# A change to a kernel

A Trainium2 kernel in Tile. Each change is traced through the code before it is run; then its result is given, and at the end why.

## The inputs

From the reference program:

~~~python
D_MODEL = 1024
BATCH = 1
SEQ = 512
DEPTH = 1
D_CONV = D_MODEL // 2
CONV_WIDTH = 31
GROUP_DIM = 64
N_HEADS = 8
N_KV_HEADS = 2
HEAD_DIM = 64
D_ATTN = N_HEADS * HEAD_DIM
D_KV = N_KV_HEADS * HEAD_DIM
WINDOW = 128
BLOCK = 128
D_IN = 2 * D_CONV + D_ATTN + 2 * D_KV
N_GROUPS = 4
EXPERTS_PER_GROUP = 8
N_EXPERTS = N_GROUPS * EXPERTS_PER_GROUP
TOP_K = 2
D_EXPERT = D_MODEL // 4
ALPHA = (2.0 * DEPTH) ** 0.25
BETA = (8.0 * DEPTH) ** -0.25
EPS = 1e-5
NEG_INF = -1e30
kernel_name = "hymba_conformer_swa_sink_hmoe_deepnorm_adaln"
_drawn_inputs = setup_inputs
def setup_inputs(seed: int = 0) -> dict:
    key = jax.random.key(seed)
    ks = jax.random.split(key, 32)
    L, D = DEPTH, D_MODEL
    nrm = lambda k, shp, s: jax.random.normal(k, shp, jnp.float32) * s
    col_scale = jnp.concatenate([
        jnp.full((2 * D_CONV,), BETA), jnp.ones((D_ATTN + D_KV,)), jnp.full((D_KV,), BETA)])
    return {
        "x": nrm(ks[0], (BATCH, SEQ, D), 1.0),
        "c": nrm(ks[1], (BATCH, D), 1.0),
        "w_ada": nrm(ks[2], (L, D, 6 * D), 0.5 * D ** -0.5),
        "b_ada": nrm(ks[3], (L, 6 * D), 0.02),
        "w_in": nrm(ks[4], (L, D, D_IN), D ** -0.5) * col_scale,
        "b_in": nrm(ks[5], (L, D_IN), 0.02),
        "conv_w": nrm(ks[6], (L, CONV_WIDTH, D_CONV), CONV_WIDTH ** -0.5),
        "conv_b": nrm(ks[7], (L, D_CONV), 0.02),
        "conv_ln_g": 1.0 + nrm(ks[8], (L, D_CONV), 0.02),
        "conv_ln_b": nrm(ks[9], (L, D_CONV), 0.02),
        "conv_out_g": 1.0 + nrm(ks[10], (L, D_CONV), 0.02),
        "sinks": nrm(ks[11], (L, N_HEADS), 0.5),
        "attn_out_g": 1.0 + nrm(ks[12], (L, D_ATTN), 0.02),
        "w_out": nrm(ks[13], (L, D_CONV + D_ATTN, D), (D_CONV + D_ATTN) ** -0.5 * BETA),
        "b_out": nrm(ks[14], (L, D), 0.02),
        "ln1_g": 1.0 + nrm(ks[15], (L, D), 0.02),
        "ln1_b": nrm(ks[16], (L, D), 0.02),
        "w_router_group": nrm(ks[17], (L, D, N_GROUPS), D ** -0.5),
        "b_router_group": nrm(ks[18], (L, N_GROUPS), 0.01),
        "w_router_expert": nrm(ks[19], (L, D, N_EXPERTS), D ** -0.5),
        "b_router_expert": nrm(ks[20], (L, N_EXPERTS), 0.01),
        "w_gate": nrm(ks[21], (L, N_EXPERTS, D, D_EXPERT), D ** -0.5 * BETA),
        "w_up": nrm(ks[22], (L, N_EXPERTS, D, D_EXPERT), D ** -0.5 * BETA),
        "w_down": nrm(ks[23], (L, N_EXPERTS, D_EXPERT, D), D_EXPERT ** -0.5 * BETA),
        "ln2_g": 1.0 + nrm(ks[24], (L, D), 0.02),
        "ln2_b": nrm(ks[25], (L, D), 0.02),
    }
def setup_inputs(seed=0):
    import zlib
    import numpy as np
    out = dict(_drawn_inputs(seed))
    spreads = {}
    factors = {'b_ada': 4.806,
     'b_in': 5.545,
     'conv_b': 7.882,
     'conv_ln_g': 8.0,
     'conv_ln_b': 8.0,
     'conv_out_g': 8.0,
     'sinks': 8.0,
     'attn_out_g': 8.0,
     'b_out': 8.0,
     'ln1_g': 2.848,
     'ln1_b': 2.85,
     'w_router_group': 4.556,
     'b_router_group': 8.0,
     'w_router_expert': 4.519,
     'b_router_expert': 8.0,
     'w_gate': 4.15,
     'w_up': 3.991,
     'w_down': 4.012,
     'ln2_g': 2.859,
     'ln2_b': 2.806}
    for name, (base, spread) in spreads.items():
        noise = np.random.default_rng([zlib.crc32(name.encode()), seed]).standard_normal(out[name].shape)
        drawn = base * np.exp(spread * noise) if base else spread * noise
        out[name] = __import__('jax').numpy.asarray(drawn.astype(out[name].dtype))
    for name, factor in factors.items():
        out[name] = (out[name] * factor).astype(out[name].dtype)
    return out
~~~

## The kernel

This version passes the check below. Parts that the changes do not touch are left out, as marked.

~~~python
from contextlib import ExitStack
import concourse.bass as bass
import concourse.tile as tile
from concourse import mybir
from concourse.masks import make_identity
from concourse._compat import with_exitstack
F32 = mybir.dt.float32
F32R = mybir.dt.float32r
BF = mybir.dt.bfloat16
I32 = mybir.dt.int32
U32 = mybir.dt.uint32
AF = mybir.ActivationFunctionType
ALU = mybir.AluOpType
ET = mybir.EngineType
AX = mybir.AxisListType
P = 128
SEQ = 512
D = 1024
NB = 4
KD = 8
NE = 32
FE = 256
DC = 512
TAPS = 31
# ... lines 25 to 29 left out
def hymba_block(ctx, tc, x, c, w_ada, b_ada, w_in, b_in, conv_w, conv_b, conv_ln_g, conv_ln_b,
                conv_out_g, sinks, attn_out_g, w_out, b_out, ln1_g, ln1_b, w_rg, b_rg, w_re, b_re,
                w_gate, w_up, w_down, ln2_g, ln2_b, out, dbg=None):
    nc = tc.nc
    x, out = x[0], out[0]
    w_ada, b_ada, w_in, w_out = w_ada[0], b_ada[0], w_in[0], w_out[0]
    w_gate, w_up, w_down = w_gate[0], w_up[0], w_down[0]
# ... lines 37 to 42 stand in the diff
    ps = pool("ps", space=bass.MemoryType.PSUM)
    mid = ExitStack()
    pm_ = mid.enter_context(tc.tile_pool(name="mid", bufs=1))
    p1 = ExitStack()
# ... lines 47 to 64 stand in the diff
    def stage_rows(key, src, n):
        r = nrow[0]
        rows[key] = r
        nrow[0] += n
        S.dma_start(stg[r:r + n, :], src)
    stage_rows("c", c[0].rearrange("(k p) -> k p", p=P), 8)
    xacc = cst.tile([P, NB, D], F32, name="xacc")
    for b in range(NB):
        nc.sync.dma_start(xacc[:, b, :], x[b * P:(b + 1) * P, :])
    stage_rows("bu", b_in[0, 0:1024].rearrange("(k p) -> k p", p=P), 8)
    stage_rows("bkv", b_in[0, 1536:1792].rearrange("(k p) -> k p", p=P), 2)
    stage_rows("cb", conv_b[0].rearrange("(k p) -> k p", p=P), 4)
    stage_rows("cg", conv_ln_g[0].rearrange("(k p) -> k p", p=P), 4)
    stage_rows("cbb", conv_ln_b[0].rearrange("(k p) -> k p", p=P), 4)
    stage_rows("cog", conv_out_g[0].rearrange("(k p) -> k p", p=P), 4)
    stage_rows("bo", b_out[0].rearrange("(k p) -> k p", p=P), 8)
    for key, src in (("bq", b_in[0, 1024:1536]), ("ag", attn_out_g[0])):
        r = nrow[0]
        rows[key] = r
        nrow[0] += 4
# ... lines 85 to 91 stand in the diff
    brb = cst.tile([P, 36], F32, name="brb")
    S.dma_start(brb[:, 0:4], bcast(b_rg[0], P))
    S.dma_start(brb[:, 4:36], bcast(b_re[0], P))
    wr = cst.tile([P, KD, 36], F32, name="wr")
    S.dma_start(wr[:, :, 0:4], w_rg[0].rearrange("(p k) g -> p k g", k=KD))
    S.dma_start(wr[:, :, 4:36], w_re[0].rearrange("(p k) g -> p k g", k=KD))
    l1g = cst.tile([P, KD], F32, name="l1g")
    S.dma_start(l1g, ln1_g[0].rearrange("(p k) -> p k", k=KD))
    l1b = cst.tile([P, KD], F32, name="l1b")
    S.dma_start(l1b, ln1_b[0].rearrange("(p k) -> p k", k=KD))
    ident = cst.tile([P, P], F32, name="ident")
    make_identity(nc, ident)
    identb = cst.tile([P, P], BF, name="identb")
    G.tensor_copy(identb, ident)
    bd = cst.tile([P, P], F32, name="bd")
    V.memset(bd, 0.0)
    V.memset(bd[0:64, 0:64], 1.0 / 64)
    V.memset(bd[64:128, 64:128], 1.0 / 64)
    on512 = cst.tile([P, P], F32, name="on512")
    V.memset(on512, 1.0 / DC)
    onesb = cst.tile([P, P], BF, name="onesb")
    V.memset(onesb, 1.0)
# ... lines 114 to 120 stand in the diff
    G.affine_select(out=maskf[:, 128:256], in_=maskf[:, 128:256], pattern=[[-1, P]],
                    compare_op=ALU.is_ge, fill=BIGN, base=0, channel_multiplier=1)
    maskb = cst.tile([P, 256], BF, name="maskb")
    G.tensor_copy(maskb, maskf)
    iota1 = cst.tile([P, 512], F32, name="iota1")
    G.iota(iota1, pattern=[[1, 512]], base=1, channel_multiplier=0, allow_small_or_imprecise_dtypes=True)
    tokc = cst.tile([P, NB], F32, name="tokc")
    G.iota(tokc, pattern=[[P, NB]], base=1, channel_multiplier=1, allow_small_or_imprecise_dtypes=True)
    epst = cst.tile([P, 1], F32, name="epst")
    V.memset(epst, EPS)
    mhalf = cst.tile([P, 1], F32, name="mhalf")
    V.memset(mhalf, -0.5)
    tp = pstp("tp_stg")
    T.transpose(tp[:, :P], stg, ident)
    col = cst.tile([P, P], F32, name="col")
    V.tensor_copy(col, tp[:, :P])
    def C(key, i=0):
        r = rows[key] + i
        return col[:, r:r + 1]
    sil = cst.tile([P, KD], F32, name="sil")
    S.activation(sil, col[:, 0:KD], AF.Silu)
    crep = cst.tile([P, KD, 32], F32, name="crep")
    V.tensor_copy(crep, sil[:, :, None].to_broadcast([P, KD, 32]))
    cw = cst.tile([P, NB, 32], F32, name="cw")
    tp = pstp("tp_cw")
    for g in range(4):
        T.transpose(tp[:, g * 32:g * 32 + TAPS], cws[:, g * P:(g + 1) * P], ident[:TAPS, :TAPS])
    V.tensor_copy(cw[:, :, 0:TAPS], tp[:, :P].rearrange("p (g t) -> p g t", t=32)[:, :, 0:TAPS])
    xT = ph.tile([P, KD, SEQ], F32, tag="b16", name="xT", bufs=1)
    for k in range(KD):
        tp = pstp("tp_x")
        for b in range(NB):
# ... lines 153 to 162 stand in the diff
            for j in range(4):
                T.matmul(acc[j * 32:(j + 1) * 32, :], crep[:, k, :], ck[:, j * 512:(j + 1) * 512],
                         start=k == 0, stop=k == KD - 1, tile_position=(0, j * 32))
            if k < KD - 1:
                yield None
        V.tensor_add(ms, acc, ms)
        yield ms
    def to_col(ms):
        tp = pstp("tp_ms")
        for q in range(4):
            T.transpose(tp[:, q * P:(q + 1) * P], ms[:, q * P:(q + 1) * P], ident)
        return tp.rearrange("p (q j r) -> p j q r", q=4, j=4)[:, :, :, 0]
    ms = list(ada(0))[-1]
    mc = to_col(ms)
    sh1 = cst.tile([P, KD], F32, name="sh1")
    sc1 = cst.tile([P, KD], F32, name="sc1")
    V.tensor_copy(sh1.rearrange("p (j q) -> p j q", j=2), mc[:, 0:2, :])
# ... lines 180 to 214 stand in the diff
    Bc = cst.tile([P, KD], F32, name="Bc")
    flat = modd.rearrange("s j n -> s (j n)")
    def later():
        for ms in ada(1):
# ... lines 219 to 233 stand in the diff
        V.tensor_add(Bc, Bc, sh2)
        Bb = w4("Bb").rearrange("p (k t) -> p k t", k=KD)
        V.tensor_copy(Bb, Bc[:, :, None].to_broadcast([P, KD, P]))
        pl = pstp("tp_rb")
        for k in range(KD):
            T.matmul(pl[:, 0:36], Bb[:, k, :], wr[:, k, :], start=k == 0, stop=k == KD - 1)
        V.tensor_add(brb, brb, pl[:, 0:36])
        V.tensor_mul(wr, wr, Gc[:, :, None].to_broadcast([P, KD, 36]))
    lat = later()
    def step(n):
        for _ in range(n):
            next(lat, None)
# ... lines 246 to 292 stand in the diff
        S.activation(rt, rt, AF.Exp, scale=-0.5)
# ... lines 294 to 398 stand in the diff
    for b in range(NB):
        V.scalar_tensor_tensor(xacc[:, b, :], xacc[:, b, :], ALPHA, row["bo"], op0=ALU.mult, op1=ALU.add)
    wo = []
    for o in range(4):
        ck = chunk(f"wo{o}").rearrange("p (k c) -> p k c", k=2)
        if o < 2:
            nc.sync.dma_start(ck, w_out[o * 256:(o + 1) * 256, :].rearrange("(k p) c -> p k c", p=P))
        else:
            wv = w_out[512:1024, :].rearrange("(s j c) n -> s c j n", s=2, j=4)
# ... lines 408 to 435 stand in the diff
        G.tensor_tensor(rst, ve, mhalf, op=ALU.pow)
        nmr = small("nmr", 1)
        V.scalar_tensor_tensor(nmr, mv[:, 0:1], -1.0, rst, op0=ALU.mult, op1=ALU.mult)
# ... lines 439 to 454 stand in the diff
        lg = small("lg", 36)
        V.tensor_add(lg, pl[:, 0:36], brb)
        V.tensor_copy(gtl[:, 0:4], lg[:, 0:4])
        g8 = small("g8", 8)
        V.max(out=g8, in_=gtl)
        gi = small("gi", 8, U32)
        V.max_index(gi, g8, gtl)
        gf = small("gf", 1)
        V.tensor_copy(gf, gi[:, 0:1])
        ng = small("ng", 1)
# ... lines 465 to 476 left out
        V.max(out=e8, in_=em)
# ... lines 478 to 484 left out
        es2 = small("es2", 1)
        S.activation(ee, e8[:, 0:2], AF.Exp, bias=ne, accum_out=es2)
        den = small("den", 1)
        V.tensor_mul(den, es2, gs)
        rden = small("rden", 1)
        V.reciprocal(rden, den)
        w2 = small("w2", 2)
        V.tensor_scalar(w2, ee, rden, None, op0=ALU.mult)
        E = small("E", 64)
        for k in range(2):
# ... lines 495 to 500 stand in the diff
                     skip_group_check=True)
        rk = small("rk", 2)
        rscr = small("rscr", 32)
        for k in range(2):
            V.scalar_tensor_tensor(rscr, E[:, k * 32:(k + 1) * 32], 1.0, prk[:, b * 32:(b + 1) * 32],
                                   op0=ALU.mult, op1=ALU.mult, accum_out=rk[:, k:k + 1])
        for k in range(2):
            Ek = E[:, k * 32:(k + 1) * 32]
            L = ph.tile([P, P], F32R, tag="L", name="L", bufs=2)
            V.tensor_scalar(L[:, 0:32], Ek, tokc[:, b:b + 1], None, op0=ALU.mult)
            V.tensor_scalar(L[:, 32:64], Ek, w2[:, k:k + 1], None, op0=ALU.mult)
# ... lines 512 to 520 stand in the diff
    V.tensor_copy(cnt, prk[:, 256:288])
    tab = cst.tile([P, 544], F32, name="tab")
    V.memset(tab[:, 512:544], 0.0)
    V.tensor_copy(tab[:, 0:512], ptab)
    NS = 8 + 4 * 32
    tk = cst.tile([P, NS], F32, name="tk")
    gt = cst.tile([P, NS], F32, name="gt")
    psl = pstp("tp_sl")
    idv = ident.rearrange("p (a j q) -> p a j q", a=4, j=4)
    for j in range(4):
        T.matmul(psl[j * 32:(j + 1) * 32, 0:32], tab[:, 0:32], idv[:, :, j, :], start=True, stop=True,
                 tile_position=(0, j * 32))
    bsl = cst.tile([P, 32], F32, name="bsl")
    V.tensor_copy(bsl, psl[:, 0:32])
    V.tensor_copy(tk[:, 0:8], bsl[:, 0:8])
    V.tensor_add(gt[:, 0:8], bsl[:, 8:16], bsl[:, 16:24])
# ... lines 537 to 543 stand in the diff
    ixa = cst.tile([P, NS], F32, name="ixa")
    V.tensor_scalar(ixa, tk, 0.0, NOSLOT, op0=ALU.is_equal, op1=ALU.mult)
    idx = cst.tile([P, NS], I32, name="idx")
    V.scalar_tensor_tensor(idx, tk, -1.0, ixa, op0=ALU.add, op1=ALU.add)
    if "xhd" in dbg:
        nc.sync.dma_start(dbg["xhd"], xhd)
        nc.sync.dma_start(dbg["x1d"].rearrange("(b p) n -> p b n", p=P), xacc)
        nc.sync.dma_start(dbg["tk"], tk)
        nc.sync.dma_start(dbg["gt"], gt)
        nc.sync.dma_start(dbg["cnt"], cnt)
# ... lines 554 to 560 stand in the diff
        G.memset(t, 0.0)
# ... lines 562 to 587 stand in the diff
                             bounds_check=SEQ - 1, oob_is_err=False)
    def to_xt(xg, nm):
        xt = mo.tile([P, KD, P], F32, tag="xt" + nm, name="xt" + nm, bufs=1)
        for hf in range(2):
            tp = pstp("tp_g")
            for q in range(4):
                T.transpose(tp[:, q * P:(q + 1) * P], xg[:, (4 * hf + q) * P:(4 * hf + q + 1) * P], ident)
            for q in range(4):
                k = 4 * hf + q
                if q % 2:
                    V.tensor_scalar(xt[:, k, :], tp[:, q * P:(q + 1) * P], Gc[:, k:k + 1], Bc[:, k:k + 1],
                                    op0=ALU.mult, op1=ALU.add)
                else:
                    S.activation(xt[:, k, :], tp[:, q * P:(q + 1) * P], AF.Identity, bias=Bc[:, k:k + 1],
# ... lines 602 to 608 stand in the diff
                         start=k == 0, stop=k == KD - 1, tile_position=(0, c0))
        sg = mo.tile([P, FE], F32, tag="sg", name="sg" + nm, bufs=2)
        S.activation(sg, gu[:, 0:FE], AF.Silu)
        a = mo.tile([P, FE], F32, tag="a", name="a" + nm, bufs=2)
        V.tensor_mul(a, sg, gu[:, FE:2 * FE])
        return a
    def down(slot, a, parts, nm):
        oh = mo.tile([P, SEQ], F32R, tag="oh" + nm, name="oh" + nm, bufs=1)
        V.tensor_scalar(oh, iota1, tk[:, slot:slot + 1], None, op0=ALU.is_equal)
        tp = pstp("tp_a")
        for q in range(2):
            T.transpose(tp[:, q * P:(q + 1) * P], a[:, q * P:(q + 1) * P], ident)
        at = mo.tile([P, 2, P], F32, tag="at", name="at" + nm, bufs=2)
        V.tensor_copy(at.rearrange("p k t -> p (k t)"), tp[:, 0:256])
        yh = mo.tile([P, D], F32R, tag="yh" + nm, name="yh" + nm, bufs=1)
# ... lines 624 to 630 stand in the diff
                             tile_position=(0, c0))
            yg = mo.tile([P, 512], F32, tag="yg", name="yg", bufs=2)
            V.scalar_tensor_tensor(yg, py, gt[:, slot:slot + 1], g2r[:, fs], op0=ALU.mult, op1=ALU.mult)
            S.activation(yh[:, fs], yg, AF.Copy)
            V.tensor_sub(yl[:, fs], yg, yh[:, fs].bitcast(F32))
        return oh, yh, yl
    def combine(oh, yh, yl):
# ... lines 638 to 654 stand in the diff
            gather(8 + e, xgb[2 + j])
        if q < 7:
            gather(q + 1, xgb[(q + 1) % 2])
        a = gate_up(xt, parts, "b")
        if pend:
# ... lines 660 to 666 stand in the diff
                               skip_runtime_bounds_check_because="counts of 512 tokens")
            def more(i, j=j, e=e, n=n):
                with tc.If(n > 32 + P * i):
# ... lines 670 to 672 left out
                    ax = gate_up(to_xt(xgb[2 + j], "x"), [(0, P, w[e])], "x")
                    combine(*down(slot, ax, [(0, P, w[e])], "x"))
# ... lines 675 to 680 stand in the diff
        S.dma_start(rows2[:, i, :], bcast(src, P))
    for b in range(NB):
        t = xacc[:, b, :]
        st = mo.tile([P, 12], F32, tag="stf", name="stf", bufs=2)
        for hf in range(2):
            V.bn_stats(st[:, hf * 6:(hf + 1) * 6], t[:, hf * 512:(hf + 1) * 512])
        mv = mo.tile([P, 2], F32, tag="mvf", name="mvf", bufs=2)
        V.bn_aggr(mv, st)
        ve = mo.tile([P, 1], F32, tag="vef", name="vef", bufs=2)
        V.tensor_scalar(ve, mv[:, 1:2], EPS, None, op0=ALU.add)
        rst = mo.tile([P, 1], F32, tag="rstf", name="rstf", bufs=2)
        G.tensor_tensor(rst, ve, mhalf, op=ALU.pow)
        nmr = mo.tile([P, 1], F32, tag="nmrf", name="nmrf", bufs=2)
        V.scalar_tensor_tensor(nmr, mv[:, 0:1], -1.0, rst, op0=ALU.mult, op1=ALU.mult)
        S.activation(t, t, AF.Identity, bias=nmr, scale=rst)
        V.tensor_mul(t, t, rows2[:, 0, :])
        V.tensor_add(t, t, rows2[:, 1, :])
# ... lines 698 to 705 stand in the diff
_OUTS = [((1, 512, 1024), 'float32')]
def kernel(**inputs):
# ... lines 708 to 712 left out
    for name in _INS:
        a = _np.ascontiguousarray(inputs[name])
        arrays[f"in_{name}_dram"] = a
        args.append(nc.dram_tensor(f"in_{name}_dram", a.shape, mybir.dt.from_np(a.dtype), kind="ExternalInput").ap())
    for i, (shape, dtype) in enumerate(_OUTS):
        dt = mybir.dt.from_np(_np.dtype(dtype))
        args.append(nc.dram_tensor(f"out_{i}_dram", shape, dt, kind="ExternalOutput").ap())
# ... lines 720 to 723 left out
~~~

## The check

Each version is built for the chip and then run in the instruction-level simulator with its race detector on. The run must end, and the outputs must be finite and agree with the reference within bounds. A version can fail by a data race, a semaphore race, a deadlock, NaN or inf, wrong values, a read of memory that it has not written, or a refusal by the build. The simulator fills memory that was never written with NaN and refuses most reads of bytes that still belong to an earlier tile. Tile gives a tile its slot at its first write; tiles of one tag take their slots in the order in which the code first writes them, while other ready work may be reordered; a deadlock over slots is found when the kernel is built.

## Change 1, to the kernel above

~~~diff
--- before.py
+++ after.py
@@ -37,6 +37,7 @@
     dbg = dbg or {}
     def pool(name, bufs=1, **kw):
         return ctx.enter_context(tc.tile_pool(name=name, bufs=bufs, **kw))
+    ctx.enter_context(tc.manual_schedule())
     cst = pool("cst")
     ringA = pool("ringA", NRA)
     dram = pool("dram", space=bass.MemoryType.DRAM)
@@ -47,18 +48,22 @@
     ph = p1.enter_context(tc.tile_pool(name="ph", bufs=1, side="right"))
     inp = ExitStack()
     pi = inp.enter_context(tc.tile_pool(name="inp", bufs=1, side="right"))
-    def psmm(name):
-        return ps.tile([P, 512], F32, tag="mm", name=name, bufs=6)
+    def psA(name):
+        return ps.tile([P, 512], F32, tag="A", name=name, bufs=4)
+    def psB(name):
+        return ps.tile([P, 512], F32, tag="B", name=name, bufs=2)
     def pstp(name):
         return ps.tile([P, 512], F32, tag="tp", name=name, bufs=2)
     def w4(name, dt=F32):
         return ph.tile([P, D], dt, tag="w4", name=name, bufs=4)
+    def k2(name, dt=F32):
+        return ph.tile([P, 512], dt, tag="k2", name=name, bufs=3)
     def bcast(ap, n):
         return bass.AP(tensor=ap.tensor, offset=ap.offset, ap=[[0, n]] + [list(a) for a in ap.ap])
     V, S, T, G = nc.vector, nc.scalar, nc.tensor, nc.gpsimd
     def chunk(name):
         return ringA.tile([P, 2048], F32, tag="ck", name=name)
-    stg = ph.tile([P, P], F32, name="stg")
+    stg = k2("stg")[:, 0:P]
     V.memset(stg, 0.0)
     rows = {}
     nrow = [0]
@@ -85,7 +90,7 @@
         sv = src.rearrange("(s j c) -> s j c", s=2, j=4)
         for s in range(2):
             S.dma_start(stg[r:r + 4, s * 64:(s + 1) * 64], sv[s])
-    cws = ph.tile([TAPS, DC], F32, name="cws")
+    cws = k2("cws")[0:TAPS, :]
     S.dma_start(cws, conv_w[0])
     sinkb = cst.tile([P, 8], F32, name="sinkb")
     S.dma_start(sinkb, bcast(sinks[0], P))
@@ -114,7 +119,7 @@
     triu = cst.tile([P, P], BF, name="triu")
     G.affine_select(out=triu, in_=onesb, pattern=[[1, P]], compare_op=ALU.is_gt, fill=0.0,
                     base=0, channel_multiplier=-1)
-    maskf = ph.tile([P, 256], F32, name="maskf")
+    maskf = k2("maskf")[:, 0:256]
     V.memset(maskf, 0.0)
     G.affine_select(out=maskf[:, 0:128], in_=maskf[:, 0:128], pattern=[[1, P]],
                     compare_op=ALU.is_gt, fill=BIGN, base=0, channel_multiplier=-1)
@@ -153,10 +158,10 @@
             T.transpose(tp[:, b * P:(b + 1) * P], xacc[:, b, k * P:(k + 1) * P], ident)
         (V.tensor_copy if k % 2 else S.copy)(xT[:, k, :], tp)
     def ada(s):
-        acc = psmm(f"ada{s}")
-        ms = ph.tile([P, 512], F32, tag="ms", name=f"ms{s}", bufs=2)
+        acc = psB(f"ada{s}")
+        ms = k2(f"ms{s}")
         for j in range(4):
-            S.dma_start(ms[j * 32:(j + 1) * 32, :], bcast(b_ada[s * 2048 + j * 512:s * 2048 + (j + 1) * 512], 32))
+            (S if s == 0 else G).dma_start(ms[j * 32:(j + 1) * 32, :], bcast(b_ada[s * 2048 + j * 512:s * 2048 + (j + 1) * 512], 32))
         for k in range(KD):
             ck = chunk(f"wa{s}_{k}")
             nc.sync.dma_start(ck, w_ada[k * P:(k + 1) * P, s * 2048:(s + 1) * 2048])
@@ -180,35 +185,31 @@
     V.tensor_scalar(sc1.rearrange("p (j q) -> p j q", j=2), mc[:, 2:4, :], 1.0, None, op0=ALU.add)
     hh = pi.tile([P, KD, SEQ], F32R, name="hh")
     hl = pi.tile([P, KD, SEQ], F32R, name="hl")
-    for k in range(KD):
-        S.activation(hh[:, k, :], xT[:, k, :], AF.Identity, bias=sh1[:, k:k + 1], scale=sc1[:, k:k + 1])
-        V.tensor_scalar(xT[:, k, :], xT[:, k, :], sc1[:, k:k + 1], sh1[:, k:k + 1],
-                        op0=ALU.mult, op1=ALU.add)
-        V.tensor_sub(hl[:, k, :], xT[:, k, :], hh[:, k, :].bitcast(F32))
-    def split(srcs, nm):
-        hi = w4("whi" + nm, F32R).rearrange("p (k c) -> p k c", k=KD)
-        lo = w4("wlo" + nm, F32R).rearrange("p (k c) -> p k c", k=KD)
+    def make_h(ks):
+        for k in ks:
+            S.activation(hh[:, k, :], xT[:, k, :], AF.Identity, bias=sh1[:, k:k + 1], scale=sc1[:, k:k + 1])
+            V.tensor_scalar(xT[:, k, :], xT[:, k, :], sc1[:, k:k + 1], sh1[:, k:k + 1],
+                            op0=ALU.mult, op1=ALU.add)
+            V.tensor_sub(hl[:, k, :], xT[:, k, :], hh[:, k, :].bitcast(F32))
+    def load_in(name, c0, c1=None):
+        ck = chunk(name).rearrange("p (k c) -> p k c", k=KD)
+        if c1 is None:
+            nc.sync.dma_start(ck, w_in[:, c0:c0 + 256].rearrange("(k p) c -> p k c", p=P))
+        else:
+            for s, c in enumerate((c0, c1)):
+                nc.sync.dma_start(ck[:, :, s * P:(s + 1) * P], w_in[:, c:c + P].rearrange("(k p) c -> p k c", p=P))
+        return ck
+    def split(srcs, nm, halves=(0, 1), got=None):
+        hi, lo = got or [w4(n + nm, F32R).rearrange("p (k c) -> p k c", k=KD) for n in ("whi", "wlo")]
         w = P // len(srcs)
-        for a in range(2):
+        for a in halves:
             for i, src in enumerate(srcs):
                 ks, cs = slice(4 * a, 4 * a + 4), slice(i * w, (i + 1) * w)
                 S.activation(hi[:, ks, cs], src[:, ks, :], AF.Copy)
                 V.tensor_sub(lo[:, ks, cs], src[:, ks, :], hi[:, ks, cs].bitcast(F32))
         return hi, lo
-    def mm3(acc, hi, lo, ah, al, ks=range(KD)):
-        ks = list(ks)
-        for i, k in enumerate(ks):
-            T.matmul(acc, hi[:, k, :], ah(k), start=i == 0, stop=False)
-            T.matmul(acc, hi[:, k, :], al(k), start=False, stop=False)
-            T.matmul(acc, lo[:, k, :], ah(k), start=False, stop=i == len(ks) - 1)
-    def proj(srcs, nm):
-        hi, lo = split(srcs, nm)
-        acc = psmm(nm)
-        mm3(acc, hi, lo, lambda k: hh[:, k, :], lambda k: hl[:, k, :])
-        return acc
     modd = dram.tile([2, 4, 512], F32, name="modd")
     g1 = cst.tile([P, KD], F32, name="g1")
-    gbo = cst.tile([P, KD], F32, name="gbo")
     sh2 = cst.tile([P, KD], F32, name="sh2")
     sc2 = cst.tile([P, KD], F32, name="sc2")
     Gc = cst.tile([P, KD], F32, name="Gc")
@@ -219,15 +220,15 @@
             yield
         mc = to_col(ms)
         V.tensor_copy(g1.rearrange("p (j q) -> p j q", j=2), mc[:, 0:2, :])
-        V.tensor_mul(gbo, g1, col[:, rows["bo"]:rows["bo"] + 8])
         for j in range(4):
-            S.dma_start(modd[0, j:j + 1, :], ms[j * 32:j * 32 + 1, :])
+            G.dma_start(modd[0, j:j + 1, :], ms[j * 32:j * 32 + 1, :])
         for ms in ada(2):
             yield
         for j in range(4):
-            S.dma_start(modd[1, j:j + 1, :], ms[j * 32:j * 32 + 1, :])
-        S.dma_start(sh2, flat[0, 1024:2048].rearrange("(p k) -> p k", k=KD))
-        S.dma_start(sc2, flat[1, 0:1024].rearrange("(p k) -> p k", k=KD))
+            G.dma_start(modd[1, j:j + 1, :], ms[j * 32:j * 32 + 1, :])
+        G.dma_start(sh2, flat[0, 1024:2048].rearrange("(p k) -> p k", k=KD))
+        G.dma_start(sc2, flat[1, 0:1024].rearrange("(p k) -> p k", k=KD))
+    def router_weights():
         V.tensor_scalar(sc2, sc2, 1.0, None, op0=ALU.add)
         V.tensor_mul(Gc, l1g, sc2)
         V.tensor_mul(Bc, l1b, sc2)
@@ -246,47 +247,104 @@
     vp = pm_.tile([P, 4, 30 + SEQ], F32, name="vp")
     V.memset(vp[:, :, 0:30], 0.0)
     y = ph.tile([P, KD, SEQ], F32, tag="b16", name="y", bufs=1)
-    for g in range(4):
-        ck = chunk(f"wu{g}").rearrange("p (k c) -> p k c", k=KD)
-        for s in range(2):
-            nc.sync.dma_start(ck[:, :, s * P:(s + 1) * P],
-                              w_in[:, s * DC + g * P:s * DC + (g + 1) * P].rearrange("(k p) c -> p k c", p=P))
-        pa = proj([ck[:, :, 0:P]], "pa")
-        pb = proj([ck[:, :, P:2 * P]], "pb")
-        sg = pm_.tile([P, 512], F32, tag="sg", name="sg", bufs=2)
-        S.activation(sg, pb, AF.Sigmoid, bias=C("bu", 4 + g))
-        V.scalar_tensor_tensor(vp[:, g, 30:], pa, C("bu", g), sg, op0=ALU.add, op1=ALU.mult)
-        step(2)
     qT = y[:, 4:8, :]
     kz = pm_.tile([P, 2, SEQ], F32, name="kz")
-    V.memset(kz, 0.0)
+    G.memset(kz, 0.0)
     vt = pm_.tile([P, NB, P], F32, name="vt")
-    cq = []
-    for s in range(2):
-        ck = chunk(f"wq{s}").rearrange("p (k c) -> p k c", k=KD)
-        nc.sync.dma_start(ck, w_in[:, 1024 + s * 256:1024 + (s + 1) * 256].rearrange("(k p) c -> p k c", p=P))
-        cq.append(ck)
-        step(2)
+    vtaps, ptaps = [], []
+    def conv_group(g):
+        yps = []
+        def v0():
+            V.tensor_scalar(y[:, g, :], vp[:, g, 0:SEQ], cw[:, g, 0:1], C("cb", g), op0=ALU.mult, op1=ALU.add)
+        def v(j):
+            V.scalar_tensor_tensor(y[:, g, :], vp[:, g, j:j + SEQ], cw[:, g, j:j + 1], y[:, g, :],
+                                   op0=ALU.mult, op1=ALU.add)
+        def p0():
+            if g >= 2:
+                merges.pop(0)()
+            yps.append(pm_.tile([P, SEQ], F32, tag="yp", name="yp", bufs=2))
+            S.activation(yps[0], vp[:, g, 1:1 + SEQ], AF.Copy, scale=cw[:, g, 1:2])
+        def p(j):
+            t = pm_.tile([P, SEQ], F32, tag="yt", name="yt", bufs=2)
+            S.activation(t, vp[:, g, j:j + SEQ], AF.Copy, scale=cw[:, g, j:j + 1])
+            G.tensor_tensor(yps[0], yps[0], t, op=ALU.add)
+        vtaps.append(v0)
+        ptaps.append(p0)
+        for j in range(2, TAPS):
+            if j <= NPT:
+                ptaps.append(lambda j=j: p(j))
+            else:
+                vtaps.append(lambda j=j: v(j))
+        return lambda: V.tensor_add(y[:, g, :], y[:, g, :], yps[0])
+    merges = []
+    def fill(nv, np_):
+        for lst, n in ((vtaps, nv), (ptaps, np_)):
+            for _ in range(min(n, len(lst))):
+                lst.pop(0)()
+    units, cks = [], {}
+    def u_src(g, half):
+        if half == 0:
+            cks["u", g] = load_in(f"wu{g}", g * P, DC + g * P)
+        return [cks["u", g][:, :, half * P:(half + 1) * P]]
+    def q_src(j):
+        if j == 0:
+            for s in range(2):
+                cks["q", s] = load_in(f"wq{s}", 1024 + s * 256)
+        return [cks["q", s][:, :, j * 64:(j + 1) * 64] for s in range(2)]
+    def kv_src(half):
+        if half == 0:
+            cks["kv"] = load_in("wkv", 1536)
+        return [cks["kv"][:, :, half * P:(half + 1) * P]]
+    held = {}
+    def post_ua(g, acc):
+        held["ua"] = acc
+    def post_ub(g, acc):
+        sg = pm_.tile([P, 512], F32, tag="sg", name="sg", bufs=2)
+        S.activation(sg, acc, AF.Sigmoid, bias=C("bu", 4 + g))
+        V.scalar_tensor_tensor(vp[:, g, 30:], held["ua"], C("bu", g), sg, op0=ALU.add, op1=ALU.mult)
+        merges.append(conv_group(g))
+    def post_q(j, acc):
+        S.activation(qT[:, j, :], acc, AF.Identity, bias=C("bq", j))
+    def post_k(acc):
+        S.activation(kz[0:64, 0, :], acc[0:64, :], AF.Identity, bias=C("bkv", 0)[0:64])
+        S.activation(kz[64:128, 1, :], acc[64:128, :], AF.Identity, bias=C("bkv", 0)[64:128])
+    def post_v(acc):
+        vT = pm_.tile([P, 512], F32, tag="sg", name="vT", bufs=2)
+        S.activation(vT, acc, AF.Identity, bias=C("bkv", 1))
+        tp = pstp("tp_v")
+        for b in range(NB):
+            T.transpose(tp[:, b * P:(b + 1) * P], vT[:, b * P:(b + 1) * P], ident)
+        V.tensor_copy(vt.rearrange("p b c -> p (b c)"), tp)
+    for g in range(4):
+        units.append((f"u{g}a", lambda g=g: u_src(g, 0), lambda a, g=g: post_ua(g, a)))
+        units.append((f"u{g}b", lambda g=g: u_src(g, 1), lambda a, g=g: post_ub(g, a)))
     for j in range(4):
-        acc = proj([ck[:, :, j * 64:(j + 1) * 64] for ck in cq], f"pq{j}")
-        S.activation(qT[:, j, :], acc, AF.Identity, bias=C("bq", j))
-    ck = chunk("wkv").rearrange("p (k c) -> p k c", k=KD)
-    nc.sync.dma_start(ck, w_in[:, 1536:1792].rearrange("(k p) c -> p k c", p=P))
-    acc = proj([ck[:, :, 0:P]], "pk")
-    S.activation(kz[0:64, 0, :], acc[0:64, :], AF.Identity, bias=C("bkv", 0)[0:64])
-    S.activation(kz[64:128, 1, :], acc[64:128, :], AF.Identity, bias=C("bkv", 0)[64:128])
-    acc = proj([ck[:, :, P:2 * P]], "pvv")
-    vT = pm_.tile([P, 512], F32, tag="sg", name="vT", bufs=2)
-    S.activation(vT, acc, AF.Identity, bias=C("bkv", 1))
-    tp = pstp("tp_v")
-    for b in range(NB):
-        T.transpose(tp[:, b * P:(b + 1) * P], vT[:, b * P:(b + 1) * P], ident)
-    V.tensor_copy(vt.rearrange("p b c -> p (b c)"), tp)
+        units.append((f"q{j}", lambda j=j: q_src(j), lambda a, j=j: post_q(j, a)))
+    units.append(("k", lambda: kv_src(0), post_k))
+    units.append(("v", lambda: kv_src(1), post_v))
+    make_h(range(0, 4))
+    cur = split(units[0][1](), units[0][0])
+    make_h(range(4, 8))
+    for i, (nm, src, post) in enumerate(units):
+        nxt = split(units[i + 1][1](), units[i + 1][0]) if i + 1 < len(units) else None
+        acc = psA(nm)
+        hi, lo = cur
+        for k in range(KD):
+            T.matmul(acc, hi[:, k, :], hh[:, k, :], start=k == 0, stop=False)
+            T.matmul(acc, hi[:, k, :], hl[:, k, :], start=False, stop=False)
+            T.matmul(acc, lo[:, k, :], hh[:, k, :], start=False, stop=k == KD - 1)
+            if k == 3 and i:
+                step(1 if i < 12 else 3)
+        post(acc)
+        fill(5, 3)
+        cur = nxt
     step(16)
     inp.close()
     att = ExitStack()
     pa_ = att.enter_context(tc.tile_pool(name="att", bufs=1, side="right", reuse_waits="tile"))
     yA = qT
+    def exp_table():
+        S.preload_act_table_set("natural_log_exp_and_others")
     def rstd(pm, nm):
         rt = pa_.tile([P, 512], F32, tag="t2", name=nm, bufs=4)
         S.activation(rt, pm, AF.Ln, bias=epst)
@@ -294,105 +352,143 @@
         return rt
     sinkj = cst.tile([P, 8], F32, name="sinkj")
     V.tensor_copy(sinkj.rearrange("p (j s) -> p j s", s=2), sinkb.rearrange("p (s j) -> p j s", s=2))
-    for b in range(NB):
+    st_ = {}
+    def scores(b):
         k0 = 0 if b else 1
-        nk = 2 - k0
         lo_key = (b - 1 + k0) * P
-        ex = pa_.tile([P, 4, 2, 256], F32, tag="ex", name="ex", bufs=2)
-        mx = pa_.tile([P, 8], F32, tag="mx", name="mx", bufs=2)
         sp = []
         for j in range(4):
-            sc = psmm("sc").rearrange("p (s n) -> p s n", s=2)
-            for s in range(2):
-                T.matmul(sc[:, s, k0 * P:], identb, maskb[:, k0 * P:], start=s == 0, stop=False,
-                         skip_group_check=True)
+            sc = psA("sc").rearrange("p (s n) -> p s n", s=2)
+            mb = maskb[:, None, k0 * P:].to_broadcast([P, 2, 256 - k0 * P])
+            T.matmul(sc[:, :, k0 * P:], identb, mb, start=True, stop=False, skip_group_check=True)
             T.matmul(sc[:, :, k0 * P:], qT[:, j, b * P:(b + 1) * P], kz[:, :, lo_key:(b + 1) * P],
                      start=False, stop=True, skip_group_check=True)
-            V.tensor_reduce(mx[:, 2 * j:2 * j + 2], sc[:, :, k0 * P:], axis=AX.X, op=ALU.max)
             sp.append(sc)
-        m = pa_.tile([P, 8], F32, tag="m", name="m", bufs=2)
-        V.scalar_tensor_tensor(m, mx, 0.125, sinkj, op0=ALU.mult, op1=ALU.max)
+        st_[b] = sp
+    def soft(b):
+        k0 = 0 if b else 1
+        sp = st_[b]
+        ex = pa_.tile([P, 4, 2, 256], F32, tag="ex", name="ex", bufs=2)
         nm = pa_.tile([P, 8], F32, tag="nm", name="nm", bufs=2)
-        V.tensor_scalar(nm, m, -1.0, None, op0=ALU.mult)
         es = pa_.tile([P, 8], F32, tag="es", name="es", bufs=2)
-        V.tensor_sub(es, sinkj, m)
-        S.activation(es, es, AF.Exp)
         rs = pa_.tile([P, 8], F32, tag="rs", name="rs", bufs=2)
-        for j in range(4):
-            for s in range(2):
-                i = 2 * j + s
-                S.activation(ex[:, j, s, k0 * P:], sp[j][:, s, k0 * P:], AF.Exp, bias=nm[:, i:i + 1], scale=0.125,
-                             accum_out=rs[:, i:i + 1])
-        V.tensor_add(rs, rs, es)
-        V.reciprocal(rs, rs)
-        for j in range(4):
-            for s in range(2):
-                i = 2 * j + s
-                V.tensor_scalar(ex[:, j, s, k0 * P:], ex[:, j, s, k0 * P:], rs[:, i:i + 1], None, op0=ALU.mult)
-        po = psmm("po")
+        for h in range(2):
+            hs = slice(4 * h, 4 * h + 4)
+            for j in (2 * h, 2 * h + 1):
+                V.tensor_reduce(nm[:, 2 * j:2 * j + 2], sp[j][:, :, k0 * P:], axis=AX.X, op=ALU.max)
+            V.scalar_tensor_tensor(nm[:, hs], nm[:, hs], 0.125, sinkj[:, hs], op0=ALU.mult, op1=ALU.max)
+            V.tensor_sub(es[:, hs], sinkj[:, hs], nm[:, hs])
+            V.tensor_scalar(nm[:, hs], nm[:, hs], -1.0, None, op0=ALU.mult)
+            for j in (2 * h, 2 * h + 1):
+                for s in range(2):
+                    i = 2 * j + s
+                    S.activation(ex[:, j, s, k0 * P:], sp[j][:, s, k0 * P:], AF.Exp, bias=nm[:, i:i + 1],
+                                 scale=0.125, accum_out=rs[:, i:i + 1])
+            S.activation(es[:, hs], es[:, hs], AF.Exp)
+        for h in range(2):
+            hs = slice(4 * h, 4 * h + 4)
+            V.tensor_add(rs[:, hs], rs[:, hs], es[:, hs])
+            V.reciprocal(rs[:, hs], rs[:, hs])
+            for j in (2 * h, 2 * h + 1):
+                for s in range(2):
+                    i = 2 * j + s
+                    V.tensor_scalar(ex[:, j, s, k0 * P:], ex[:, j, s, k0 * P:], rs[:, i:i + 1], None, op0=ALU.mult)
+        st_[b] = ex
+    def values(b):
+        k0 = 0 if b else 1
+        ex = st_[b]
+        pts = {}
         for kt in range(k0, 2):
             for s in range(2):
                 tp = pstp("tp_p")
                 for j in range(4):
                     T.transpose(tp[:, j * P:(j + 1) * P], ex[:, j, s, kt * P:(kt + 1) * P], ident)
-                pT = pa_.tile([P, 512], F32, tag="pT", name="pT", bufs=2)
-                S.copy(pT, tp)
-                T.matmul(po[s * 64:(s + 1) * 64, :], vt[:, b - 1 + kt, s * 64:(s + 1) * 64], pT,
+                pT = pa_.tile([P, 512], F32, tag="pT", name="pT", bufs=4)
+                (V.tensor_copy if s else S.copy)(pT, tp)
+                pts[kt, s] = pT
+        po = psB("po")
+        for kt in range(k0, 2):
+            for s in range(2):
+                T.matmul(po[s * 64:(s + 1) * 64, :], vt[:, b - 1 + kt, s * 64:(s + 1) * 64], pts[kt, s],
                          start=kt == k0, stop=kt == 1, tile_position=(0, s * 64))
         sq = pa_.tile([P, 512], F32, tag="t2", name="sqa", bufs=4)
         S.activation(sq, po, AF.Square)
-        pm = psmm("pm")
+        st_[b] = po, sq
+    def att_rms(b):
+        po, sq = st_[b]
+        pm = psB("pm")
         T.matmul(pm, bd, sq, start=True, stop=True)
         rt = rstd(pm, "rta")
         V.tensor_mul(yA[:, :, b * P:(b + 1) * P], po.rearrange("p (j t) -> p j t", j=4),
                      rt.rearrange("p (j t) -> p j t", j=4))
+    def conv_ln():
+        pm = psB("lnm")
+        for g in range(4):
+            T.matmul(pm, on512, y[:, g, :], start=g == 0, stop=g == 3)
+        sqs = []
+        for g in range(4):
+            V.tensor_sub(y[:, g, :], y[:, g, :], pm)
+            sq = pa_.tile([P, 512], F32, tag="t2", name="sqc", bufs=4)
+            S.activation(sq, y[:, g, :], AF.Square)
+            sqs.append(sq)
+        return sqs
+    def conv_ln2(sqs):
+        pv = psB("lnv")
+        for g in range(4):
+            T.matmul(pv, on512, sqs[g], start=g == 0, stop=g == 3)
+        rc = rstd(pv, "rc")
+        for g in range(4):
+            V.tensor_mul(y[:, g, :], y[:, g, :], rc)
+        for g in range(4):
+            S.activation(y[:, g, :], y[:, g, :], AF.Silu, bias=C("cbb", g), scale=C("cg", g))
+    def conv_rms():
+        for g in range(4):
+            sq = pa_.tile([P, 512], F32, tag="t2", name="sqr", bufs=4)
+            S.activation(sq, y[:, g, :], AF.Square)
+            pm = psB("rm")
+            T.matmul(pm, bd, sq, start=True, stop=True)
+            rt = rstd(pm, "rtr")
+            V.scalar_tensor_tensor(y[:, g, :], y[:, g, :], C("cog", g), rt, op0=ALU.mult, op1=ALU.mult)
+    exp_table()
+    scores(0)
+    fill(8, 8)
+    soft(0)
+    scores(1)
+    values(0)
+    fill(8, 8)
+    soft(1)
+    att_rms(0)
+    fill(99, 99)
+    for m in merges:
+        m()
+    scores(2)
+    values(1)
+    soft(2)
+    att_rms(1)
+    router_weights()
+    sqs = conv_ln()
+    scores(3)
+    values(2)
+    soft(3)
+    att_rms(2)
+    conv_ln2(sqs)
+    exp_table()
+    values(3)
+    att_rms(3)
+    conv_rms()
     for j in range(4):
         V.tensor_scalar(yA[:, j, :], yA[:, j, :], C("ag", j), None, op0=ALU.mult)
-    for g in range(4):
-        V.tensor_scalar(y[:, g, :], vp[:, g, 0:SEQ], cw[:, g, 0:1], C("cb", g), op0=ALU.mult, op1=ALU.add)
-        yp = pm_.tile([P, SEQ], F32, tag="yp", name="yp", bufs=1)
-        S.activation(yp, vp[:, g, 1:1 + SEQ], AF.Copy, scale=cw[:, g, 1:2])
-        for j in range(2, TAPS):
-            if j <= NPT:
-                t = pm_.tile([P, SEQ], F32, tag="yt", name="yt", bufs=2)
-                S.activation(t, vp[:, g, j:j + SEQ], AF.Copy, scale=cw[:, g, j:j + 1])
-                G.tensor_tensor(yp, yp, t, op=ALU.add)
-            else:
-                V.scalar_tensor_tensor(y[:, g, :], vp[:, g, j:j + SEQ], cw[:, g, j:j + 1], y[:, g, :],
-                                       op0=ALU.mult, op1=ALU.add)
-        V.tensor_add(y[:, g, :], y[:, g, :], yp)
-    pm = psmm("lnm")
-    for g in range(4):
-        T.matmul(pm, on512, y[:, g, :], start=g == 0, stop=g == 3)
-    pv = psmm("lnv")
-    for g in range(4):
-        V.tensor_sub(y[:, g, :], y[:, g, :], pm)
-        sq = pa_.tile([P, 512], F32, tag="t2", name="sqc", bufs=4)
-        S.activation(sq, y[:, g, :], AF.Square)
-        T.matmul(pv, on512, sq, start=g == 0, stop=g == 3)
-    rc = rstd(pv, "rc")
-    for g in range(4):
-        V.tensor_mul(y[:, g, :], y[:, g, :], rc)
-    for g in range(4):
-        S.activation(y[:, g, :], y[:, g, :], AF.Silu, bias=C("cbb", g), scale=C("cg", g))
-    for g in range(4):
-        sq = pa_.tile([P, 512], F32, tag="t2", name="sqr", bufs=4)
-        S.activation(sq, y[:, g, :], AF.Square)
-        pm = psmm("rm")
-        T.matmul(pm, bd, sq, start=True, stop=True)
-        rt = rstd(pm, "rtr")
-        V.scalar_tensor_tensor(y[:, g, :], y[:, g, :], C("cog", g), rt, op0=ALU.mult, op1=ALU.mult)
     if "yc" in dbg:
         nc.sync.dma_start(dbg["yc"], y)
     mid.close()
+    att.close()
     ringB = pool("ringB", NRB, reuse_waits="tile")
-    att.close()
     rws = ExitStack()
     pr = rws.enter_context(tc.tile_pool(name="rows", bufs=1, side="right", reuse_waits="tile"))
     row = {}
     for nm_, src in (("g1", flat[0, 0:1024]), ("bo", b_out[0]), ("lg", ln1_g[0]), ("lb", ln1_b[0])):
         row[nm_] = pr.tile([P, D], F32, name="r" + nm_)
-        S.dma_start(row[nm_], bcast(src, P))
+        G.dma_start(row[nm_], bcast(src, P))
     G.tensor_tensor(row["bo"], row["bo"], row["g1"], op=ALU.mult)
     G.tensor_scalar(row["lg"], row["lg"], ALPHA, None, op0=ALU.mult)
     G.tensor_scalar(row["lb"], row["lb"], ALPHA, None, op0=ALU.mult)
@@ -408,28 +504,58 @@
             for s in range(2):
                 nc.sync.dma_start(ck[s * 64:(s + 1) * 64], wv[s][:, 2 * (o - 2):2 * (o - 1), :])
         wo += [ck[:, 0, :], ck[:, 1, :]]
+    seq = [ringA] * 4 + [ringB] * NRB + [ringA] * (NRA - 4)
+    NR = len(seq)
+    nck = [0]
+    W = {}
+    def echunk(name):
+        r = seq[nck[0] % NR]
+        nck[0] += 1
+        return r.tile([P, 2048], F32, tag="ck", name=name)
+    def load_gu(e, a):
+        t = echunk(f"gu{e}_{a}").rearrange("p (m k f) -> p m k f", m=2, k=4)
+        for m, w in enumerate((w_gate, w_up)):
+            nc.sync.dma_start(t[:, m], w[e].rearrange("(p k) f -> p k f", k=KD)[:, 4 * a:4 * a + 4, :])
+        W[e, a] = t
+    def load_dn(e):
+        t = echunk(f"dn{e}").rearrange("p (k n) -> p k n", k=2)
+        nc.sync.dma_start(t, w_down[e].rearrange("(k p) n -> p k n", p=P))
+        W[e, 2] = t
+    loads = []
+    for q in range(8):
+        es = [8 * j + q for j in range(4)]
+        loads += [lambda e=e, a=a: load_gu(e, a) for e in es for a in range(2)]
+        loads += [lambda e=e: load_dn(e) for e in es]
+    def emit_loads(upto):
+        while loads and nck[0] < upto:
+            loads.pop(0)()
+    emit_loads(NR)
     xhd = dram.tile([SEQ, D], F32, name="xhd")
-    ptab = ps.tile([P, 512], F32, tag="mm", name="ptab", bufs=6)
-    prk = ps.tile([P, 512], F32, tag="mm", name="prk", bufs=6)
+    ptab = psB("ptab")
+    prk = psB("prk")
     Aall = cst.tile([P, NB, 36], BF, name="Aall")
     gtl = cst.tile([P, 8], F32, name="gtl")
     V.memset(gtl, -3e38)
     def small(nm, n, dt=F32):
         return ph.tile([P, n], dt, tag="s_" + nm, name=nm, bufs=2)
-    for b in range(NB):
-        t = xacc[:, b, :]
-        st = small("st", 12)
-        for hf in range(2):
+    sx = {}
+    def oproj(b, hf):
+            t = xacc[:, b, :]
+            if hf == 0:
+                sx[b, "st"] = small("st", 12)
+            st = sx[b, "st"]
             fs = slice(hf * 512, (hf + 1) * 512)
-            po = psmm("po")
+            po = psA("po")
             for i, k in enumerate([4, 5, 6, 7, 0, 1, 2, 3]):
                 T.matmul(po, y[:, k, b * P:(b + 1) * P], wo[k][:, fs], start=i == 0, stop=i == KD - 1)
-            tm = ph.tile([P, 512], F32, tag="tm", name="tm", bufs=2)
+            tm = k2("tm")
             V.tensor_mul(tm, po, row["g1"][:, fs])
             V.tensor_add(t[:, fs], t[:, fs], tm)
             V.bn_stats(st[:, hf * 6:(hf + 1) * 6], t[:, fs])
+    def norm1(b):
+        t = xacc[:, b, :]
         mv = small("mv", 2)
-        V.bn_aggr(mv, st)
+        V.bn_aggr(mv, sx[b, "st"])
         ve = small("ve", 1)
         V.tensor_scalar(ve, mv[:, 1:2], EPS, None, op0=ALU.add)
         rst = small("rst", 1)
@@ -439,16 +565,22 @@
         xh = w4("xh")
         xhv = xh.rearrange("t (k p) -> t p k", p=P)
         S.activation(xhv, t.rearrange("t (p k) -> t p k", k=KD), AF.Identity, bias=nmr, scale=rst)
-        nc.sync.dma_start(xhd[b * P:(b + 1) * P, :], xh)
+        S.dma_start(xhd[b * P:(b + 1) * P, :], xh)
         tv = t.rearrange("t (p k) -> t p k", k=KD)
         G.tensor_tensor(tv, xhv, row["lg"].rearrange("t (p k) -> t p k", k=KD), op=ALU.mult)
         G.tensor_tensor(t, t, row["lb"], op=ALU.add)
+        sx[b, "xh"] = xh
+    def xh_t(b):
+        xh = sx[b, "xh"]
         xhT = w4("xhT").rearrange("p (k t) -> p k t", k=KD)
         for hf in range(2):
             tp = pstp("tp_h")
             for q in range(4):
                 T.transpose(tp[:, q * P:(q + 1) * P], xh[:, (4 * hf + q) * P:(4 * hf + q + 1) * P], ident)
             (V.tensor_copy if hf else S.copy)(xhT[:, 4 * hf:4 * hf + 4, :].rearrange("p k t -> p (k t)"), tp)
+        sx[b, "xhT"] = xhT
+    def route(b):
+        xhT = sx[b, "xhT"]
         pl = pstp("tp_l")
         for k in range(KD):
             T.matmul(pl[:, 0:36], xhT[:, k, :], wr[:, k, :], start=k == 0, stop=k == KD - 1)
@@ -495,6 +627,9 @@
             V.tensor_scalar(E[:, k * 32:(k + 1) * 32], iota1[:, 0:32], -1.0, ef[:, k:k + 1],
                             op0=ALU.add, op1=ALU.is_equal)
         V.tensor_add(Aall[:, b, 0:32], E[:, 0:32], E[:, 32:64])
+        sx[b, "E"], sx[b, "w2"] = E, w2
+    def table(b):
+        E, w2 = sx[b, "E"], sx[b, "w2"]
         T.matmul(prk[:, b * 32:(b + 1) * 32], triu, Aall[:, b, 0:32], start=True, stop=b == 0, skip_group_check=True)
         for bb in range(b):
             T.matmul(prk[:, b * 32:(b + 1) * 32], onesb, Aall[:, bb, 0:32], start=False, stop=bb == b - 1,
@@ -512,9 +647,23 @@
             V.scalar_tensor_tensor(L[:, 64:96], Ek, w2[:, k:k + 1], L[:, 32:64].bitcast(F32),
                                    op0=ALU.mult, op1=ALU.subtract)
             V.tensor_copy(L[:, 96:128], Ek)
-            R = ph.tile([P, 512], F32R, tag="R", name="R", bufs=2)
+            R = k2("R", F32R)
             V.tensor_scalar(R, iota1, -1.0, rk[:, k:k + 1], op0=ALU.add, op1=ALU.is_equal)
             T.matmul(ptab, L, R, start=b == 0 and k == 0, stop=b == NB - 1 and k == 1, skip_group_check=True)
+    for b in range(NB):
+        oproj(b, 0)
+        if b > 1:
+            table(b - 2)
+        if b:
+            xh_t(b - 1)
+        oproj(b, 1)
+        norm1(b)
+        if b:
+            route(b - 1)
+    table(2)
+    xh_t(3)
+    route(3)
+    table(3)
     for b in range(NB):
         T.matmul(prk[:, 256:288], onesb, Aall[:, b, 0:32], start=b == 0, stop=b == NB - 1, skip_group_check=True)
     cnt = cst.tile([P, 32], I32, name="cnt")
@@ -537,7 +686,7 @@
     psx = pstp("tp_sx")
     for j in range(4):
         T.transpose(psx[:, j * P:(j + 1) * P], tab[:, 32 + j * P:32 + (j + 1) * P], ident)
-    xsl = ph.tile([P, 4, 4, 32], F32, name="xsl")
+    xsl = k2("xsl").rearrange("p (j a e) -> p j a e", j=4, a=4)
     V.tensor_copy(xsl.rearrange("p j a e -> p (j a e)"), psx)
     V.tensor_copy(tk[:, 8:NS].rearrange("p (j e) -> p j e", j=4), xsl[:, :, 0, :])
     V.tensor_add(gt[:, 8:NS].rearrange("p (j e) -> p j e", j=4), xsl[:, :, 1, :], xsl[:, :, 2, :])
@@ -554,7 +703,6 @@
     rws.close()
     p1.close()
     mo = pool("mo", side="right", reuse_waits="tile")
-    ringC = pool("ringC", NRC, side="right", reuse_waits="tile")
     xgb = []
     for i in range(6):
         t = mo.tile([P, D], F32, name=f"xg{i}")
@@ -562,26 +710,6 @@
         xgb.append(t)
     g2r = mo.tile([P, D], F32, name="g2r")
     S.dma_start(g2r, bcast(flat[1, 1024:2048], P))
-    nck = [0]
-    def echunk(name):
-        n = nck[0] % (NRA + NRB + NRC)
-        nck[0] += 1
-        r = ringA if n < NRA else ringB if n < NRA + NRB else ringC
-        return r.tile([P, 2048], F32, tag="ck", name=name)
-    def load_quad(q):
-        es = [8 * j + q for j in range(4)]
-        W = {}
-        for e in es:
-            for a in range(2):
-                t = echunk(f"gu{e}_{a}").rearrange("p (m k f) -> p m k f", m=2, k=4)
-                for m, w in enumerate((w_gate, w_up)):
-                    nc.sync.dma_start(t[:, m], w[e].rearrange("(p k) f -> p k f", k=KD)[:, 4 * a:4 * a + 4, :])
-                W[e, a] = t
-        for e in es:
-            t = echunk(f"dn{e}").rearrange("p (k n) -> p k n", k=2)
-            nc.sync.dma_start(t, w_down[e].rearrange("(k p) n -> p k n", p=P))
-            W[e, 2] = t
-        return es, W
     def gather(slot, t):
         G.indirect_dma_start(out=t, out_offset=None, in_=xhd,
                              in_offset=bass.IndirectOffsetOnAxis(ap=idx[:, slot:slot + 1], axis=0),
@@ -602,7 +730,7 @@
                                  scale=Gc[:, k:k + 1])
         return xt
     def gate_up(xt, parts, nm):
-        gu = psmm("gu")
+        gu = psA("gu")
         for k in range(KD):
             for c0, m, w in parts:
                 T.matmul(gu[c0:c0 + m, :], xt[:, k, c0:c0 + m], w[k // 4][:, :, k % 4, :],
@@ -624,7 +752,7 @@
         yl = mo.tile([P, D], F32R, tag="yl" + nm, name="yl" + nm, bufs=1)
         for n in range(2):
             fs = slice(n * 512, (n + 1) * 512)
-            py = psmm("py")
+            py = psA("py")
             for k in range(2):
                 for c0, m, w in parts:
                     T.matmul(py[c0:c0 + m, :], at[:, k, c0:c0 + m], w[2][:, k, fs], start=k == 0, stop=k == 1,
@@ -638,17 +766,16 @@
         for n in range(2):
             fs = slice(n * 512, (n + 1) * 512)
             for b in range(NB):
-                pc = psmm("pc")
+                pc = psB("pc")
                 T.matmul(pc, oh[:, b * P:(b + 1) * P], yh[:, fs], start=True, stop=False)
                 T.matmul(pc, oh[:, b * P:(b + 1) * P], yl[:, fs], start=False, stop=True)
                 V.tensor_add(xacc[:, b, fs], xacc[:, b, fs], pc)
     ENG = [ET.PE, ET.Activation, ET.DVE, ET.Pool]
-    quads = [load_quad(0)]
     gather(0, xgb[0])
     xt = to_xt(xgb[0], "b")
     pend = None
     for q in range(8):
-        es, W = quads[q]
+        es = [8 * j + q for j in range(4)]
         w = {e: [W[e, i] for i in range(3)] for e in es}
         parts = [(j * 32, 32, w[e]) for j, e in enumerate(es)]
         for j, e in enumerate(es):
@@ -660,7 +787,6 @@
             combine(*pend)
         pend = down(q, a, parts, "b")
         if q < 7:
-            quads.append(load_quad(q + 1))
             xt = to_xt(xgb[(q + 1) % 2], "b")
         for j, e in enumerate(es):
             n = nc.values_load(cnt[0:1, e:e + 1], min_val=0, max_val=SEQ, engines=ENG,
@@ -675,6 +801,7 @@
                     if i < 3:
                         more(i + 1)
             more(0)
+            emit_loads(12 * q + (2 * j + 2 if j < 3 else 12) + NR)
     combine(*pend)
     rows2 = echunk("rw").rearrange("p (a n) -> p a n", a=2)
     for i, src in enumerate((ln2_g[0], ln2_b[0])):
@@ -698,8 +825,7 @@
         nc.sync.dma_start(out[b * P:(b + 1) * P, :], t)
 NPT = 13
 NRA = 8
-NRB = 3
-NRC = 2
+NRB = 6
 _INS = ['x', 'c', 'w_ada', 'b_ada', 'w_in', 'b_in', 'conv_w', 'conv_b', 'conv_ln_g', 'conv_ln_b',
         'conv_out_g', 'sinks', 'attn_out_g', 'w_out', 'b_out', 'ln1_g', 'ln1_b', 'w_router_group',
         'b_router_group', 'w_router_expert', 'b_router_expert', 'w_gate', 'w_up', 'w_down', 'ln2_g', 'ln2_b']
~~~

### Trace

1. The diff in order.
 - `manual_schedule()` is entered.
 - PSUM tag `mm` (6 bufs) becomes `A` (4) and `B` (2), with `tp` at 2.
 - Tag `k2` (3 bufs of 2 KiB) takes over `stg`, `cws`, `maskf`, `ms`, `tm`, `R` and `xsl`.
 - `ada` uses `psB` and `k2`; the bias rows for s > 0 and the `modd` transfers in `later()` move to gpsimd.
 - `make_h`, `load_in` and `split` replace the old projection code; `gbo` is removed; `router_weights` leaves the generator.
 - Fourteen units run with weights one unit ahead in `w4` (4 bufs). Conv taps become queued closures; `yp` has 2 bufs.
 - Attention becomes `scores`/`soft`/`values`/`att_rms`, with `conv_ln` and `conv_ln2` placed between them and `conv_rms` after them. Tag `t2` stays at 4 bufs, `pT` goes to 4.
 - `att.close()` moves above `ringB`; the row loads move to gpsimd.
 - Expert loads are issued early over ringA/ringB (8 + 6); ringC is removed.
 - The routing loop is staggered over `b`; the expert loop uses `psA` for gu/py and `psB` for pc.

2. `k2` with 3 slots: can `ms0` find one? The first three tiles are stg, cws and maskf. `ms0` follows `T.transpose(tp[:, :P], stg, ident)`, which ends stg. cws's slot is ended by the `tp_cw` transposes and maskf's by `G.tensor_copy(maskb, maskf)`, both written before `ms1` and `ms2`. Closed.

3. Steps of `later()`: ada(1) yields 8 times and ada(2) yields 8. Units i=1..11 step once (11), and i=12,13 step three times (6), so 17 in all. The 17th call runs past the last yield and issues the `sh2`/`sc2` loads, ahead of `router_weights()`. Closed.

4. `w4` during the units: `split` of unit 0 fills two slots and unit 1 the other two. Unit 2's `split` is written after unit 0's matmuls, so its two slots are released by earlier code. The last trip has `nxt=None`. Tag `A` holds at most `ua` and the current accumulators, below 4. Closed.

5. Conv closures: each group has 18 vector taps (v0 and j=14..30) and 13 others (p0 and j=2..13). `p0` for g=2 calls `merges.pop(0)()`, which is group 0's merge, before its own `yp` first write, so the third `yp` does not wait on later code. Group 0's `v0` is popped at unit 1, far earlier; the 27th p tap comes about nine fills later. Group 1's merge comes at the 40th p tap, by which time its 36 leading vector taps have run. Both lists are empty after the second `fill(8, 8)`, before the remaining merges, so `fill(99, 99)` finds nothing left. Closed.

6. Attention slots, tag `A`: `scores(0)` fills all four banks; `soft(0)` reads each one before `scores(1)`. The same holds for b=1,2,3. Closed. The new mask operand is a zero-step broadcast view read as a moving operand of 2×256 = 512 columns, one bank, within the limit in the Trainium skill's "PSUM — Partial Sum Buffer". Closed.

7. Attention slots, tag `B`, in code order: po0, pm0, po1, pm1, lnm, po2, pm2, lnv, po3, pm3, rm. With two banks, po2 needs pm1 or po1, both read in `att_rms(1)`. pm2 needs lnm, whose four `V.tensor_sub(y[:, g, :], y[:, g, :], pm)` come earlier. By count alone this tag is sound, but it fixes an order: lnv is first written after pm2.

8. Tag `t2`, `bufs=4`. Who takes slots? `sqa` in `values`, `rt` in `rstd`, `sqc` in `conv_ln`, `sqr` in `conv_rms`. By the calls:
 - `values(0)`: sqa0. `att_rms(0)`: rta0, after which sqa0 is dead.
 - `values(1)`: sqa1. `att_rms(1)`: rta1. All four are dead once `V.tensor_mul(yA[...])` of b=1 runs.
 - `conv_ln()`: sqc0..sqc3, four tiles, `sqs.append(sq)`, returned unread.
 - `scores(3)`, then `values(2)`: `sq = pa_.tile([P, 512], F32, tag="t2", name="sqa", bufs=4)` and `S.activation(sq, po, AF.Square)`. This is a fifth tile while all four slots hold sqc.

9. Are the sqc tiles read anywhere before `values(2)`? Their only reader is `T.matmul(pv, on512, sqs[g], ...)` in `conv_ln2`. The calls read `values(2)`, `soft(3)`, `att_rms(2)`, then `conv_ln2(sqs)`. The previous code read each sqc in the same loop trip that made it, so four slots sufficed there; now all four stay live across two other users of the tag.

10. Could anything reorder past it? In written order, sqa2 on ScalarE waits for a sqc release, which is a TensorE lnv matmul. TensorE must first do `T.matmul(pm, bd, sq, ...)` of `att_rms(2)`, which reads sqa2. Even if other ready work may move, lnv is a tag `B` tile and may not be first written before pm2, the tag's preceding tile, while pm2's only writer needs sqa2. The cycle is sqa2 → sqc release → lnv → pm2 → sqa2. It holds for either reading of `manual_schedule`, and depends on no data value.

11. Space, which the build could refuse first. The expert phase is the tightest.
 - Rings: 14 × 8192 = 114688.
 - `mo`: xg 24576, g2r 4096, xt 8192, sg 2048, a 2048, oh 4096, at 2048, yh 8192, yl 8192, yg 4096, small tiles 384: 67968.
 - `cst`: xacc 16384, iota1 2048, tab 2176, tk/gt/ixa/idx 2176, wr 1152, crep 1024, and the remaining printed tiles about 5056: 30016.
 - Total 212672 against about 212,800 usable (about 208 KiB). It fits by only about 150 bytes, as far as the printed tiles go. The attention phase is below 200 KiB (cst 29, ringA 64, mid 26, ph about 42, att 32). Closed on the printed lines, with the omitted lines as the remainder.

12. Remaining places. `emit_loads(NR)` puts the last four ringA chunks into slots of `wo`, read by later `oproj`. The sync queue would wait there, but `xhd` stores moved to `S.dma_start`, so `oproj` does not need that queue. Routing: ptab and prk hold both `B` banks while `oproj` uses `A`; both are copied out before `pc`. `E`/`w2` with 2 bufs: E0 is read by `table(0)` before `route(2)` makes E2. `xh2` takes xh0's slot after `xh_t(0)`. In the expert loop, chunk 14 goes to the slot of gu0_0, whose readers, the `more` block included, precede `emit_loads`. No further fault found.

13. Weighing: the four-slot tag `t2` is exhausted by sqc0..3 when sqa2 needs a slot, and the only release lies behind an instruction that needs sqa2. This is certain on every schedule and concerns slots, so it would be found while building. The thin space margin is the only rival and adds up to a fit. The forecast is a deadlock over slots.

Verdict before the run: it deadlocks (chance of passing: 3 in 100).

### Result

The version deadlocked.

~~~text
DeadlockException: Deadlock detected!
Tile sqa_1455 (needed by I-1456, InstActivation from kernel.py::415) is waiting for a slot of tag 't2' of pool 'att' (bufs=4); all of that tag's slots are held by sqc_1399, sqc_1402, sqc_1405, sqc_1408.
If the tiles on a line above must be live at the same time, raise bufs= for their tag or give some of them another tag.
  line 846, in kernel: with tile.TileContext(nc) as tc:
~~~

## Trying a fix

Steps 8 to 10 found this: `sqa_1455` is `values(2)`'s square, and the four holders of `t2` in pool `att` are `conv_ln`'s `sqc` tiles. A repair can give them slots that `values(2)` and `att_rms(2)` never need; a tag of their own keeps the staggered order.

~~~diff
--- before.py
+++ after.py
@@ -429,5 +429,5 @@
         for g in range(4):
             V.tensor_sub(y[:, g, :], y[:, g, :], pm)
-            sq = pa_.tile([P, 512], F32, tag="t2", name="sqc", bufs=4)
+            sq = pa_.tile([P, 512], F32, tag="sqc", name="sqc", bufs=4)
             S.activation(sq, y[:, g, :], AF.Square)
             sqs.append(sq)
~~~

The four `sqc` tiles fill exactly four slots once, and every remaining `t2` tile is released by earlier code. The new tag adds 8192 bytes per partition; attention then totals about 202 KiB against 208 KiB, and `att` closes before `ringB`, so later phases are unchanged. The early loads that wait for the slots of `wo` are the remaining risk, since the first deadlock could hide a fault there. Chance of passing: 77 in 100.

The patched version passed the check.

The pass confirms that four slots of their own for `sqc` end the deadlock, and that the early loads did not hide a second fault the check sees; the patched version was not run on a chip. The patch cures the fault for the check and keeps the staggered order whole. It gives up 8192 bytes per partition while `att` is open. Raising all four `t2` lines to five slots is another place by count, not run.

## Why change 1 failed

The deciding rule is given with the check: a tile takes its slot at its first write, and tiles of one tag are first written in code order. Before the change, the `sqc` line stood in a loop that ran its `pv` matmul in the same trip. Each square's reader was therefore written before any other user of `t2` asked for a slot, and waiting for a slot was enough.

On a chip. The build stops while the instructions are being ordered, so no program exists and nothing reaches a chip.

The trace in hindsight. The deciding steps are 8, 9 and 10, and they hold. Recounted: 17 generator calls, 18 and 13 taps, and 114688 + 67968 + 30016 = 212672, which is about 150 bytes under the usable space of about 212,800. The space sum in step 11 counts printed tiles only, so its fit rested on the left-out lines adding no more than about 150 bytes. The patched version adds one four-slot tag to `att`, which closes before `ringB`, and leaves the expert phase's pools and buffer counts as they were. Its pass settles the space doubt there and the slot doubts of steps 2 to 7 and 12.

To carry over. When a fused loop is split into a function that makes tiles and a later one that reads them, count the tiles of that tag left unread and add the tiles of the same tag, first written between the two calls, that are live at one time; compare the sum with `bufs`. A sum above `bufs` is a deadlock when the readers that would free a slot cannot run before the tile that waits for it, as here, where the order of tag `B` puts `lnv` after `pm2`.
